# A change to a kernel

A Trainium2 kernel in raw Bass. Each change is traced through the code before it is run; then its result is given, and at the end why.

## The inputs

From the reference program:

~~~python
D_MODEL = 1024
BATCH = 1
SEQ = 512
DEPTH = 1
DEC_BATCH = 8
DEC_SEQ = 8
PAST_LEN = 4096
PAGE_SIZE = 128
D_CONV = D_MODEL // 2
CONV_W = 31
N_HEADS = 4
HEAD_DIM = D_MODEL // N_HEADS
D_MLSTM = N_HEADS * HEAD_DIM
D_FF = -(-8 * D_MODEL // (3 * 256)) * 256
CHUNK = 64
EPS = 1e-6
D_IN = 2 * D_CONV + 4 * D_MLSTM + 2 * N_HEADS + 2 * D_MODEL
kernel_name = "hybrid_conformer_mlstm_decode_step"
_drawn_inputs = setup_inputs
def setup_inputs(seed: int = 0) -> dict:
    key = jax.random.key(seed)
    ks = jax.random.split(key, 24)
    f32 = jnp.float32
    nrm = lambda k, shape, s: jax.random.normal(k, shape, f32) * s
    f_off = 2 * D_CONV + 4 * D_MLSTM + N_HEADS
    b_in = nrm(ks[5], (DEPTH, D_IN), 0.02)
    b_in = b_in.at[:, f_off:f_off + N_HEADS].add(3.0)
    return {
        "x_prompt": nrm(ks[0], (BATCH, SEQ, D_MODEL), 1.0),
        "x_sample": nrm(ks[1], (DEC_BATCH, DEC_SEQ, D_MODEL), 1.0),
        "cache_conv": nrm(ks[2], (DEPTH, DEC_BATCH, CONV_W - 1, D_CONV), 0.5),
        "state_mlstm_C": nrm(ks[3], (DEPTH, DEC_BATCH, N_HEADS, HEAD_DIM, HEAD_DIM), 0.05),
        "state_mlstm_n": nrm(ks[4], (DEPTH, DEC_BATCH, N_HEADS, HEAD_DIM), 0.1),
        "state_mlstm_m": nrm(ks[6], (DEPTH, DEC_BATCH, N_HEADS), 0.5),
        "g_mix_norm": 1.0 + nrm(ks[7], (DEPTH, D_MODEL), 0.02),
        "w_in": nrm(ks[8], (DEPTH, D_MODEL, D_IN), D_MODEL ** -0.5),
        "b_in": b_in,
        "w_dwconv": nrm(ks[9], (DEPTH, CONV_W, D_CONV), CONV_W ** -0.5),
        "b_dwconv": nrm(ks[10], (DEPTH, D_CONV), 0.02),
        "g_conv_norm": 1.0 + nrm(ks[11], (DEPTH, D_CONV), 0.02),
        "b_conv_norm": nrm(ks[12], (DEPTH, D_CONV), 0.02),
        "w_conv_out": nrm(ks[13], (DEPTH, D_CONV, D_MODEL), D_CONV ** -0.5),
        "g_mlstm_norm": 1.0 + nrm(ks[14], (DEPTH, D_MLSTM), 0.02),
        "w_out": nrm(ks[15], (DEPTH, D_MODEL, D_MODEL), D_MODEL ** -0.5),
        "g_ffn_norm": 1.0 + nrm(ks[16], (DEPTH, D_MODEL), 0.02),
        "w_ffn_in": nrm(ks[17], (DEPTH, D_MODEL, 2 * D_FF), D_MODEL ** -0.5),
        "w_ffn_out": nrm(ks[18], (DEPTH, D_FF, D_MODEL), D_FF ** -0.5),
        "g_final": 1.0 + nrm(ks[19], (D_MODEL,), 0.02),
    }
def setup_inputs(seed=0):
    import zlib
    import numpy as np
    out = dict(_drawn_inputs(seed))
    spreads = {}
    factors = {'b_dwconv': 4.055,
     'g_conv_norm': 6.853,
     'b_conv_norm': 8.0,
     'g_mlstm_norm': 8.0,
     'g_ffn_norm': 4.145,
     'g_final': 2.835}
    for name, (base, spread) in spreads.items():
        noise = np.random.default_rng([zlib.crc32(name.encode()), seed]).standard_normal(out[name].shape)
        drawn = base * np.exp(spread * noise) if base else spread * noise
        out[name] = __import__('jax').numpy.asarray(drawn.astype(out[name].dtype))
    for name, factor in factors.items():
        out[name] = (out[name] * factor).astype(out[name].dtype)
    return out
~~~

## The kernel

This version passes the check below. Parts that the changes do not touch are left out, as marked.

~~~python
from contextlib import ExitStack
import numpy as np
import concourse.bass as bass
from concourse import mybir
F32 = mybir.dt.float32
F32R = mybir.dt.float32r
ALU = mybir.AluOpType
ACT = mybir.ActivationFunctionType
P = 128
D = 1024
KT = D // P
TP, TS = 512, 64
T = TP + TS
HALF = T // 2
SB, SL = 8, 8
SG = SB // 2
GT = SG * SL
RING = 3
NH, HD = 4, 256
VE = HD + 1
NB = TP // P
DC = 512
CT = DC // P
CW = 31
PAST = CW - 1
FF = 2816
FT = FF // P
GROUPS = (8, 8, 6)
EPS = 1e-6
BIG = 1e30
U_A = 0
N_A = 2 * CT
U_B = U_A + N_A
PER_HEAD = 10
U_GA = U_B + NH * PER_HEAD
U_CO = U_GA + KT
N_CO = KT // 2
U_O = U_CO + N_CO
U_FF = U_O + KT
U_E, U_F, Q_E = [], [], []
_u, _q = U_FF, 0
for _g in GROUPS:
    U_E.append(_u)
    U_F.append(_u + 2 * _g)
    Q_E.append(_q)
    _u += 2 * _g + KT
    _q += _g
NU = _u
V_BIAS = 0
V_GMIX = U_CO
V_GFFN = V_GMIX + KT
V_GFIN = V_GFFN + KT
V_GMN = V_GFIN + KT
V_GCN = V_GMN + KT
V_BCN = V_GCN + CT
V_BDW = V_BCN + CT
V_WDW = V_BDW + CT
NV = V_WDW + CT * CW
I_G = 0
I_EM = 5
I_WS = 10
I_OFF = 15
I_WI = 21
NI = 22
OFF = {}
# ... lines 66 to 68 left out
S_USE, T_USE, I_USE, K_USE, PV_USE, CP_USE, CS_USE, N_USE, HT_USE = 0, 5, 10, 11, 13, 18, 20, 28, 29
USES = 32
READER = ["dve"] * 5 + ["act"] * (5 + 1 + 2 + 5 + 2) + ["dve"] * (8 + 1 + 3)
ACT_USES, DVE_USES = READER.count("act"), READER.count("dve")
W_OFF = [0, 512, 896, 1152, 1280]
W_COLS = 1280 + TS
Y_POOL = 3
SQ1 = KT // 2 + 1
START = 1
C_B = START + N_A // 2
C_GA = C_B + NH * PER_HEAD // 2
C_CO = C_GA + KT // 2
C_O = C_CO + N_CO // 2
# ... lines 82 to 84 left out
C_E, C_F = [], []
# ... lines 86 to 91 left out
POOL_SET = 17
DVE_HEAD_STEPS = 89
CONV_TAPS = (4, 5, 5, 5, 4, 4, 2, 2, 0, 0)
class Tally:
    def __init__(self, eng, sem):
        self.eng, self.sem, self.n, self.turn = eng, sem, 0, 0
    def on(self, ins):
        ins.then_inc(self.sem, 1)
        self.n += 1
    def settle(self, back=0):
        self.eng.wait_ge(self.sem, self.turn + (self.n - back))
    def loop(self, i, per):
        self.start, self.per, self.turn = self.n, per, i * per
    def end(self, iters):
        assert self.n - self.start == self.per, f"per iteration: {self.n - self.start}, not {self.per}"
        self.n, self.turn = self.start + iters * self.per, 0
def build(nc, xT, vecs, gate_w, gate_b, cache, w_cgcv, w_head, w_ga, w_co, w_o, w_fi, w_fo0, w_fo1, w_fo2,
          st_c, st_n, st_m, y, conv_p, conv_s, cn_p, m_p, c_s, n_s, m_s):
    with ExitStack() as ctx:
        place = [-(-nc.sbuf_base // 32) * 32]
        def sb(name, cols, dt=F32, parts=P):
            shape = [parts] + (list(cols) if isinstance(cols, (list, tuple)) else [cols])
            t = nc.alloc_sbuf_tensor_at(name, shape, dt, offset=place[0])
            place[0] += -(-4 * int(np.prod(shape[1:])) // 32) * 32
            return t
        def sem(name):
            return ctx.enter_context(nc.semaphore(name))
# ... lines 119 to 121 left out
        h_lo = sb("h_lo", [KT, T], F32R)
        raw = sb("raw", [2, KT * P])
        w_hi = sb("w_hi", [2, KT * P], F32R)
        w_lo = sb("w_lo", [2, KT * P], F32R)
        vec = sb("vec", NV)
        mean_d = sb("mean_d", P)
# ... lines 128 to 217 left out
        c_lo = sb("c_lo", [CT, T], F32R)
        m_hi = sb("m_hi", [KT, T], F32R)
        m_lo = sb("m_lo", [KT, T], F32R)
        assert place[0] <= nc.sbuf_usable_end, place[0]
        place[0] = pool_base
        hid_hi = sb("hid_hi", [8, T], F32R)
        hid_lo = sb("hid_lo", [8, T], F32R)
        assert place[0] <= head_base + 2 * CT * T * 4
        ps = ctx.enter_context(nc.psum_tensor("ps", [P, 8, 512], F32))
        def slot(s):
            return ps[:, 2 * s:2 * s + 2, 0:HALF]
        def bank(k):
            return ps[:, 4 + k % 4, :]
        def halves(t, j):
            if isinstance(j, int):
                return t[:, j, :].rearrange("p (b n) -> p b n", b=2)
            return t[:, bass.ds(j, 1), :].rearrange("p o (b n) -> p (o b) n", b=2)
        def flat(t):
            return t[:, :].rearrange("p (b n) -> p b n", b=2)
        def row(t, j):
            if isinstance(j, int):
                return t[:, j, :]
            return t[:, bass.ds(j, 1), :].rearrange("p o n -> p (o n)")
        def vcol(c, parts=P):
            return vec[0:parts, c:c + 1] if isinstance(c, int) else vec[0:parts, bass.ds(c, 1)]
        x_loaded = [sem(f"x_loaded{k}") for k in range(KT)]
        vec_loaded = sem("vec_loaded")
        gw_loaded = sem("gw_loaded")
        gb_loaded = sem("gb_loaded")
        m0_loaded = sem("m0_loaded")
        cache_loaded = sem("cache_loaded")
        n_loaded = sem("n_loaded")
        cs_loaded = sem("cs_loaded")
        raw_loaded = [sem(f"raw_loaded{s}") for s in range(2)]
        consts_ready = sem("consts_ready")
        masks_ready = sem("masks_ready")
        head_bufs_set = sem("head_bufs_set")
        hi_ready = sem("hi_ready")
        lo_ready = sem("lo_ready")
        unit_done = sem("unit_done")
        slot_read = [sem(f"slot_read{s}") for s in range(4)]
        sq_ready = sem("sq_ready")
        sq_added = sem("sq_added")
        sq_added_odd = sem("sq_added_odd")
        sum_done = sem("sum_done")
        xghi_ready = sem("xg_hi_ready")
        xglo_ready = sem("xg_lo_ready")
        hf_ready = sem("hf_ready")
        hhi_ready = sem("h_hi_ready")
        hlo_ready = sem("h_lo_ready")
        h2lo_ready = sem("ffn_input_lo_ready")
        sig_ready = sem("sigmoid_ready")
        a_ready = sem("a_ready")
        gstat_hi = sem("gstat_hi_ready")
        gstat_lo = sem("gstat_lo_ready")
        gates_done = sem("gates_done")
        gt_ready = sem("gt_ready")
        fabs_ready = sem("fabs_ready")
        ln_ready = sem("ln_ready")
        mrow_ready = sem("mrow_ready")
        exps_in = sem("exp_rows_ready")
        exps_out = sem("exps_done")
        turned = sem("cols_turned")
        negm_spread = sem("negm_spread")
        mdiag_ready = sem("mdiag_ready")
        w_ready = sem("w_ready")
        qm_ready = sem("qm_ready")
        gb_used = sem("gb_used")
        attn_ready = sem("attn_ready")
        act_read = sem("bank_read_by_act")
        dve_read = sem("bank_read_by_dve")
        wv_ready = sem("wv_ready")
        place_ready = sem("placement_ready")
        kvsplit_ready = sem("samples_kv_split")
        wvs_ready = sem("wvs_ready")
        pvhi_ready = sem("weights_and_v_hi_ready")
        pvlo_ready = sem("weights_and_v_lo_ready")
        cshi_ready = sem("old_state_hi_ready")
        cslo_ready = sem("old_state_lo_ready")
# ... lines 297 to 333 left out
        def _(sp):
            for s in (slot_read[0], slot_read[1], act_read, dve_read, gb_used, hidlo_ready, cp_free):
                sp.sem_inc(s, START)
            sp.dma_start(vec[:, :], vecs).then_inc(vec_loaded, 16)
            sp.dma_start(gw[:, :, :], gate_w).then_inc(gw_loaded, 16)
            for k in range(KT):
                sp.dma_start(x[:, k, :], xT[:, k, :]).then_inc(x_loaded[k], 16)
                if k == 0:
                    sp.dma_start(raw[:, 0, :], w_cgcv[0]).then_inc(raw_loaded[0], 16)
            sp.dma_start(raw[:, 1, :], w_cgcv[1]).then_inc(raw_loaded[1], 16)
            sp.dma_start(gb[:, :], gate_b).then_inc(gb_loaded, 16)
            sp.dma_start(m0[:, :], st_m).then_inc(m0_loaded, 16)
            sp.dma_start(a_s[:, :, :, 0:PAST], cache).then_inc(cache_loaded, 16)
            sp.dma_start(nst[:, :, :, :], st_n).then_inc(n_loaded, 16)
            def loads(base, w, count, cols=KT * P, first=0):
                with sp.Fori(first, count // 2) as i:
                    for s in range(2):
                        sp.wait_ge(lo_ready, i * 2 + (base + s - 1))
                        sp.dma_start(raw[:, s, 0:cols], w[bass.ds(i * 2 + s, 1)].rearrange("o p n -> (o p) n"))\
                          .then_inc(raw_loaded[s], 16)
            loads(U_A, w_cgcv, N_A, first=1)
# ... lines 355 to 357 left out
            for c in range(N_CO):
                sp.wait_ge(lo_ready, U_CO + c - 1)
                sp.dma_start(raw[:, c % 2, :], w_co[c]).then_inc(raw_loaded[c % 2], 16)
                for k in range(2 * c, 2 * c + 2):
                    sp.dma_start(x[:, k, :], xT[:, k, :]).then_inc(x_reloaded, 16)
            loads(U_O, w_o, KT)
            for g, w in enumerate((w_fo0, w_fo1, w_fo2)):
                loads(U_E[g], w_fi[2 * Q_E[g]:2 * (Q_E[g] + GROUPS[g])], 2 * GROUPS[g])
                loads(U_F[g], w, KT, GROUPS[g] * P)
            for n in range(KT - Y_POOL):
                sp.wait_ge(y_ready, n + 1)
# ... lines 369 to 374 left out
        def _(pool):
# ... lines 376 to 380 left out
            for k in range(1, KT, 2):
                pool.wait_ge(sq_ready, k + 1)
                if k == 1:
                    pool.tensor_copy(hf[:, 0, :], tmp[:, 1, :]).then_inc(sq_added_odd, 1)
                else:
                    pool.wait_ge(sq_added_odd, k // 2)
                    pool.tensor_tensor(hf[:, 0, :], hf[:, 0, :], tmp[:, 1, :], ALU.add).then_inc(sq_added_odd, 1)
# ... lines 388 to 399 left out
            steps.on(pool.affine_select(out=ident[:, :], in_=ident[:, :], compare_op=ALU.not_equal, fill=1.0,
                                        base=0, pattern=[[-1, P]], channel_multiplier=1))
            steps.on(pool.affine_select(out=cmask[:, :], in_=cmask[:, :], compare_op=ALU.is_ge, fill=-BIG,
                                        base=0, pattern=[[1, P]], channel_multiplier=-1))
            steps.on(pool.affine_select(out=smask[:, :], in_=smask[:, :], compare_op=ALU.is_ge, fill=-BIG,
                                        base=0, pattern=[[1, TS]], channel_multiplier=-1))
            steps.on(pool.affine_select(out=onehot[:, :], in_=onehot[:, :], compare_op=ALU.is_ge, fill=0.0,
                                        base=0, pattern=[[-SL, SB]], channel_multiplier=1))
            steps.on(pool.affine_select(out=sel[:, :, :], in_=sel[:, :, :], compare_op=ALU.is_equal, fill=0.0,
                                        base=0, pattern=[[-1, NH], [0, P]], channel_multiplier=1))
            steps.settle()
            sm = smask[:, :].rearrange("p (b j) -> p b j", b=SB)
            pool.affine_select(out=sm, in_=sm, compare_op=ALU.is_ge, fill=-BIG,
                               base=0, pattern=[[-SL, SB], [0, SL]], channel_multiplier=1).then_inc(masks_ready, 1)
            pool.affine_select(out=onehot[:, :], in_=onehot[:, :], compare_op=ALU.is_ge, fill=0.0,
                               base=SL - 1, pattern=[[SL, SB]], channel_multiplier=-1).then_inc(masks_ready, 1)
            for k in range(KT):
                pool.wait_ge(hhi_ready, k + 1)
# ... lines 418 to 436 left out
            def states(h, last=False):
# ... lines 438 to 445 left out
                                       .broadcast_to([3 * GT, SG, HD]),
                                       oh96[0:3 * GT, :].unsqueeze(2).broadcast_to([3 * GT, SG, HD]), ALU.mult)\
                        .then_inc(wvs_ready, 1)
                pool.wait_ge(act_read, h * ACT_USES + (START + ACT_USES))
                pool.dma_start(cn_p[bass.ds(h, 1)].rearrange("o p k v -> (o p) k v"), cp[:, :, :])\
                    .then_inc(cp_stored, 16)
                pool.wait_ge(dve_read, h * DVE_USES + (START + 13))
                pool.dma_start(c_s[bass.ds(h, 1)].rearrange("o p b k v -> (o p) b k v"), cs[:, :, :, :])\
                    .then_inc(cs_stored, 16)
                pool.wait_ge(cs_stored, h * 16 + 16)
                pool.wait_ge(cp_stored, h * 16 + 16)
                pool.sem_inc(cp_free, 1)
                if not last:
                    pool.dma_start(cs[:, :, :, :], st_c[bass.ds(h + 1, 1)].rearrange("o p b k v -> (o p) b k v"))\
                        .then_inc(cs_loaded, 16)
            with pool.Fori(0, NH - 1) as h:
                states(h)
            states(NH - 1, last=True)
            pool.wait_ge(dve_read, START + NH * DVE_USES)
            pool.dma_start(n_s, nnew[:, :, :, :]).then_inc(out_stored, 16)
            for j in range(CT):
                pool.wait_ge(chi_ready, j + 1)
                pool.tensor_tensor(c_lo[:, j, :], conv[:, j, :], c_hi[:, j, :].bitcast(F32), ALU.subtract)\
                    .then_inc(clo_ready, 1)
            pool.wait_ge(cp_stored, 16 * NH)
            pool.wait_ge(out_stored, 16 * 5)
            with pool.Fori(0, KT) as j:
                pool.wait_ge(mhi_ready, j + 1)
                pool.tensor_tensor(row(m_lo, j), row(merged, j), row(m_hi, j).bitcast(F32), ALU.subtract)\
                    .then_inc(mlo_ready, 1)
            pool.wait_ge(rs_ready, 3)
            for g, n in enumerate(GROUPS):
                with pool.Fori(0, n // 2) as i:
                    for s in range(2):
                        pool.wait_ge(slot_read[2 * s + 1], i + (C_E[g][2 * s + 1] + 1))
                        pool.tensor_tensor(hf[:, s, :], hf[:, s, :], rs[:, :], ALU.mult).then_inc(hid_ready, 1)
                        pool.wait_ge(hidhi_ready, i * 2 + (Q_E[g] + s + 1))
                        pool.tensor_tensor(row(hid_lo, i * 2 + s), hf[:, s, :], row(hid_hi, i * 2 + s).bitcast(F32),
                                           ALU.subtract).then_inc(hidlo_ready, 1)
            pool.wait_ge(xfin_ready, KT)
            for b in range(2):
                pool.wait_ge(rs_ready, 4 + b)
                for k in range(Y_POOL):
                    at = slice(b * HALF, (b + 1) * HALF)
                    ins = pool.tensor_tensor(x[:, k, at], x[:, k, at], rs[:, at], ALU.mult)
                    if b:
                        ins.then_inc(y_pool_ready, 1)
                    else:
                        steps.on(ins)
        @block.scalar
        def _(act):
            steps = Tally(act, act_step)
            def split_hi(pair, s, first=False):
                act.wait_ge(raw_loaded[s], pair * 16 + 16)
                if not first:
                    act.wait_ge(unit_done, pair * 2 + (s - 1))
                act.activation(w_hi[:, s, :], raw[:, s, :], ACT.Copy).then_inc(hi_ready, 1)
            act.wait_ge(consts_ready, 3)
            steps.on(act.activation(warm[:, :], eps[:, :], ACT.Copy))
            act.wait_ge(vec_loaded, 16)
            for k in range(KT):
                act.wait_ge(x_loaded[k], 16)
                act.activation(xg_hi[:, k, :], x[:, k, :], ACT.Copy, scale=vcol(V_GMIX + k)).then_inc(xghi_ready, 1)
                if k >= 2:
                    act.wait_ge(sq_added_odd if k % 2 else sq_added, k // 2)
                act.activation(tmp[:, k % 2, :], x[:, k, :], ACT.Square).then_inc(sq_ready, 1)
                if k == 1:
                    split_hi(0, 0, True)
                if k == 0:
                    act.wait_ge(gw_loaded, 16)
                    act.wait_ge(pool_step, 1)
                    for g in range(2):
                        act.activation(gstat[:, :, 64 * g:64 * g + NH], gw[:, :, NH * g:NH * g + NH], ACT.Copy)\
                            .then_inc(gstat_hi, 1)
            split_hi(0, 1, True)
            def deviation(s, done_sem, n):
                act.wait_ge(done_sem, n)
                act.activation(flat(rs), slot(s), ACT.Sqrt, bias=eps[:, :]).then_inc(slot_read[s], 1)
            def norm_hi(k):
                act.wait_ge(hf_ready, k + 1)
                act.activation(h_hi[:, k, :], hf[:, k % 2, :], ACT.Copy).then_inc(hhi_ready, 1)
            def conv_gate(pair):
                act.wait_ge(slot_read[0], pair + START + 1)
                act.activation(tmp[:, pair % 2, :], tmp[:, pair % 2, :], ACT.Sigmoid, bias=vcol(2 * pair))\
                    .then_inc(sig_ready, 1)
# ... lines 531 to 533 left out
            for g in range(2):
                act.activation(gt[:, g, :].rearrange("p (b n) -> p b n", b=2),
                               ps[64 * g + 32:64 * g + 32 + NH, 4:6, 0:HALF], ACT.Copy).then_inc(gt_ready, 1)
            split_hi(1, 0)
            conv_gate(0)
            split_hi(1, 1)
            act.wait_ge(fabs_ready, 1)
            steps.on(act.activation(ft[:, :], ft[:, :], ACT.Exp, scale=-1.0))
            steps.settle()
            act.activation(ft[:, :], ft[:, :], ACT.Ln, bias=1.0).then_inc(ln_ready, 1)
# ... lines 544 to 546 left out
            act.wait_ge(mrow_ready, 1)
            act.activation(rows[:, I_EM * P:I_EM * P + T], mrow[:, :], ACT.Exp, scale=-1.0).then_inc(exps_out, 1)
            split_hi(3, 0)
            act.wait_ge(exps_in, 1)
# ... lines 551 to 563 left out
            def keep_negm(h):
                act.wait_ge(negm_spread, h + 1)
                act.activation(halves(negm, h), slot(3 - h % 2), ACT.Copy).then_inc(slot_read[3 - h % 2], 1)
            keep_negm(0)
            split_hi(4, 1)
            for h in range(1, NH):
                keep_negm(h)
            def evac_bias(h, j, dst):
                act.wait_ge(unit_done, h * PER_HEAD + (U_B + j + 1))
                act.activation(dst, slot(j % 2), ACT.Identity, bias=vcol(h * PER_HEAD + (U_B + j)))\
                    .then_inc(slot_read[j % 2], 1)
# ... lines 575 to 577 left out
            with act.Fori(0, NH) as h:
                def hi_of(j):
                    split_hi(h * (PER_HEAD // 2) + (U_B + j + 2) // 2, j % 2)
                def use(k):
                    act.wait_ge(attn_ready, h * USES + (k + 1))
# ... lines 583 to 587 left out
                def gcol(item, parts=P):
                    return cols[0:parts, item, bass.ds(h, 1)]
# ... lines 590 to 603 left out
                def old_hi(b):
                    if b >= RING:
                        act.wait_ge(old_used, h * SB + (b - RING + 1))
                    act.activation(cs_hi[:, b % RING, :], cs[:, b, :, :].rearrange("p k v -> p (k v)"), ACT.Copy)\
                        .then_inc(cshi_ready, 1)
                act.wait_ge(cs_loaded, h * 16 + 16)
                for b in range(RING):
                    old_hi(b)
                for i in range(5):
                    use(T_USE + i)
                    n = P if i < NB else TS
                    act.activation(kvn[0:n, i, 0:2 * HD], bank(T_USE + i)[0:n, :], ACT.Copy).then_inc(act_read, 1)
                for b in range(RING, SB):
                    old_hi(b)
                use(I_USE)
                act.activation(inter_lo[0:TS, :], bank(I_USE)[TS:P, 0:HD], ACT.Copy)
                act.activation(inter[0:TS, :], bank(I_USE)[0:TS, 0:HD + SB], ACT.Copy).then_inc(act_read, 1)
                for g in range(2):
                    use(K_USE + g)
                    act.activation(stk[0:3 * GT, g, :], bank(K_USE + g)[0:3 * GT, :], ACT.Copy).then_inc(act_read, 1)
                act.wait_ge(dve_read, h * DVE_USES + (START + 5))
                act.activation(w2_hi[:, :], wts[:, 0:W_OFF[NB]], ACT.Copy).then_inc(pvhi_ready, 1)
                act.wait_ge(act_read, h * ACT_USES + (START + 5))
                act.activation(v_hi[:, :, :], kvn[:, 0:NB, HD:2 * HD + 2], ACT.Copy).then_inc(pvhi_ready, 1)
                for j in range(6, 8):
                    hi_of(j)
# ... lines 630 to 632 left out
                for i in range(5):
                    use(PV_USE + i)
                    n = P if i < NB else TS
                    act.activation(num[0:n, i, :], bank(PV_USE + i)[0:n, 0:VE], ACT.Copy).then_inc(act_read, 1)
                act.wait_ge(cp_free, h + START)
                for k in range(2):
                    use(CP_USE + k)
                    act.activation(cp[:, k, :], bank(CP_USE + k)[:, 0:VE], ACT.Copy).then_inc(act_read, 1)
                act.wait_ge(hvar_ready, h + 1)
                act.activation(small[:, 2, :], small[:, 1, :], ACT.Sqrt, bias=eps[:, :]).then_inc(hdev_ready, 1)
# ... lines 643 to 648 left out
            def ga_unit(i, s):
                split_hi(i + (U_GA + 2) // 2, s)
                act.wait_ge(unit_done, i * 2 + (U_GA + s + 1))
                act.activation(halves(ga, i * 2 + s), slot(s), ACT.Sigmoid, bias=vcol(i * 2 + (U_GA + s)))\
                    .then_inc(slot_read[s], 1)
# ... lines 654 to 665 left out
            for j in range(CT):
                if j == CT // 2:
                    ga_unit(2, 0)
                act.wait_ge(cnorm_ready, j + 1)
                act.activation(conv[:, j, :], conv[:, j, :], ACT.Silu, bias=vcol(V_BCN + j), scale=vcol(V_GCN + j))\
                    .then_inc(csilu_ready, 1)
                act.wait_ge(csilu_ready, j + 1)
                act.activation(c_hi[:, j, :], conv[:, j, :], ACT.Copy).then_inc(chi_ready, 1)
            for i, s in ((2, 1), (3, 0), (3, 1)):
                ga_unit(i, s)
            act.wait_ge(out_stored, 16 * 5)
            act.wait_ge(cp_stored, 16 * NH)
            act.wait_ge(cs_stored, 16 * NH)
            with act.Fori(0, N_CO // 2) as i:
                for p in range(2):
                    for o in range(2):
                        j = i * 4 + (2 * p + o)
                        act.wait_ge(m_ready, j + 1)
                        act.activation(row(m_hi, j), row(merged, j), ACT.Copy).then_inc(mhi_ready, 1)
                        if o == 0:
                            split_hi(i + (U_CO + 2) // 2, p)
            def squares(i, base, contents, sq_base, last=False):
                for s in range(2):
                    act.wait_ge(slot_read[s], i + (contents + 1))
                    act.wait_ge(sq_added, i * 2 + (sq_base + s - 1))
                    act.activation(tmp[:, s, :], row(x, i * 2 + s), ACT.Square).then_inc(sq_ready, 1)
                    if base == U_O:
                        act.activation(row(h_hi, i * 2 + s), row(x, i * 2 + s), ACT.Copy,
                                       scale=vcol(i * 2 + (V_GFFN + s))).then_inc(hhi_ready, 1)
                    if not last:
                        split_hi(i + (base + 2) // 2, s)
                    if base != U_O:
                        act.activation(row(x, i * 2 + s), row(x, i * 2 + s), ACT.Copy,
                                       scale=vcol(i * 2 + (V_GFIN + s))).then_inc(xfin_ready, 1)
            with act.Fori(0, KT // 2) as i:
                squares(i, U_O, C_O, SQ1)
            deviation(2, sum_done, 2)
            for g, n in enumerate(GROUPS):
                with act.Fori(0, n // 2) as i:
                    for p in range(2):
                        split_hi(i * 2 + (U_E[g] // 2 + p + 1), 0)
                        act.wait_ge(slot_read[2 * p], i + (C_E[g][2 * p] + 1))
                        act.activation(tmp[:, p, :], tmp[:, p, :], ACT.Silu).then_inc(silu_ready, 1)
                        split_hi(i * 2 + (U_E[g] // 2 + p + 1), 1)
                        act.wait_ge(hid_ready, i * 2 + (Q_E[g] + p + 1))
                        act.activation(row(hid_hi, i * 2 + p), hf[:, p, :], ACT.Copy).then_inc(hidhi_ready, 1)
                if g < len(GROUPS) - 1:
                    with act.Fori(0, KT // 2) as i:
                        for s in range(2):
                            split_hi(i + (U_F[g] + 2) // 2, s)
            with act.Fori(0, KT // 2 - 1) as i:
                squares(i, U_F[-1], C_F[-1], SQ1 + KT)
            squares(KT // 2 - 1, U_F[-1], C_F[-1], SQ1 + KT, last=True)
            deviation(2, sum_done, 3)
        @block.tensor
        def _(pe):
            def unit(u, s, w, occupied, hi, lo, nkt, ready=None):
                pe.wait_ge(lo_ready, u + 1)
                pe.wait_ge(slot_read[s], occupied)
                for k in range(nkt):
                    if ready is not None:
                        ready(k)
                    for wt, parts in ((w_hi, (hi, lo)), (w_lo, (hi,))):
                        for src in parts:
                            for b in range(2):
                                last = pe.matmul(ps[:, 2 * s + b, 0:HALF], wt[:, w, k * P:k * P + P],
                                                 src[:, k, b * HALF:b * HALF + HALF],
                                                 start=(k == 0 and wt is w_hi and src is hi),
                                                 stop=(k == nkt - 1 and wt is w_lo))
                last.then_inc(unit_done, 1)
            def mean(s, weights, src, done):
                for b in range(2):
                    last = pe.matmul(ps[:, 2 * s + b, 0:HALF], weights[:, :], src[:, b * HALF:b * HALF + HALF],
                                     start=True, stop=True)
                last.then_inc(done, 1)
            pe.wait_ge(gstat_hi, 2)
            pe.wait_ge(gstat_lo, 2)
            def gate_tile(k):
                pe.wait_ge(xglo_ready, k + 1)
                for src in (xg_hi, xg_lo):
                    for b in range(2):
                        last = pe.matmul(ps[:, 4 + b, 0:HALF], gstat[:, k, :], src[:, k, b * HALF:b * HALF + HALF],
                                         start=(k == 0 and src is xg_hi), stop=(k == KT - 1 and src is xg_lo))
                if k == KT - 1:
                    last.then_inc(gates_done, 1)
            gate_tile(0)
            gate_tile(1)
            def beside_first_unit(k):
                if k + 2 < KT:
                    gate_tile(k + 2)
                elif k == KT - 1:
                    pe.wait_ge(consts_ready, 2)
                    pe.wait_ge(sq_added, SQ1)
                    mean(3, mean_d, acc, sum_done)
# ... lines 760 to 773 left out
            for h in range(NH):
                s = 3 - h % 2
                pe.wait_ge(slot_read[s], (1 if s == 3 else 2) + h // 2)
                for b in range(2):
                    last = pe.matmul(ps[:, 2 * s + b, 0:HALF], sel[:, h, :], nrow[:, b * HALF:b * HALF + HALF],
# ... lines 779 to 783 left out
            with pe.Fori(0, NH) as h:
                def head_unit(j, beside=None):
                    unit(h * PER_HEAD + (U_B + j), j % 2, j % 2, h * (PER_HEAD // 2) + (C_B + j // 2), h_hi, h_lo, KT,
                         ready=beside)
                def use(k):
                    samples = (S_USE + 4, T_USE + 4, PV_USE + 4, HT_USE + 2)
                    if k + 1 in samples and k >= 3:
                        read(k - 3)
                    if k in samples:
                        return
                    if k == 0:
                        pe.wait_ge(act_read, h * ACT_USES + START)
                        pe.wait_ge(dve_read, h * DVE_USES + START)
                    elif k >= 4:
                        read(k - 4)
                def read(k):
                    if READER[k] == "act":
                        pe.wait_ge(act_read, h * ACT_USES + (READER[:k].count("act") + START + 1))
                    else:
                        pe.wait_ge(dve_read, h * DVE_USES + (READER[:k].count("dve") + START + 1))
                for j in range(6):
# ... lines 805 to 807 left out
                for s in range(5):
                    use(S_USE + s)
                    t0, n, rows_ = (s * P, TP - s * P, P) if s < NB else (TP, TS, TS)
                    for k in range(2):
                        last = pe.matmul(bank(S_USE + s)[0:rows_, 0:n], qkv[:, 1, k, t0:t0 + rows_],
# ... lines 813 to 816 left out
                for s in range(5):
                    use(T_USE + s)
                    n = P if s < NB else TS
                    for c in range(4):
                        last = pe.transpose(bank(T_USE + s)[0:n, c * P:c * P + P],
# ... lines 822 to 825 left out
                def old_state(b):
                    pe.wait_ge(cslo_ready, h * SB + (b + 1))
                    for src in ((cs_hi, cs_lo) if b == 0 else (cs_lo, cs_hi)):
                        n = 2 * TS if src is cs_hi else TS
                        for k in range(2):
                            last = pe.matmul(bank(I_USE)[0:n, 0:HD], qm[:, k, b * 2 * TS:b * 2 * TS + n],
                                             src[:, b % RING, k * HD:k * HD + HD], start=(b == 0 and k == 0 and n > TS),
                                             stop=(b == SB - 1 and k == 1 and n > TS))
                    last.then_inc(old_used, 1)
# ... lines 835 to 852 left out
                for t in range(5):
# ... lines 854 to 857 left out
                    if t < NB:
                        for s in range(t + 1):
# ... lines 860 to 864 left out
                            last = pe.matmul(bank(PV_USE + t)[:, 0:VE + 1], w2_lo[:, o:o + P], v_hi[:, s, :],
                                             start=False, stop=(s == t))
                    else:
                        last = pe.matmul(bank(PV_USE + t)[0:TS, 0:VE], wts[0:TS, W_OFF[NB]:W_COLS],
                                         kvn[0:TS, NB, HD:2 * HD + 1], start=True, stop=True)
# ... lines 870 to 878 left out
                def state_update(b):
                    use(CS_USE + b)
                    for k in range(2):
                        last = pe.matmul(bank(CS_USE + b)[:, k * HD:k * HD + HD],
                                         stk[0:3 * GT, b // SG, k * P:k * P + P],
                                         wvs[0:3 * GT, b, :], start=True, stop=True)
                    last.then_inc(attn_ready, 1)
# ... lines 886 to 904 left out
            def ga_unit(i, s):
                unit(i * 2 + (U_GA + s), s, s, i + C_GA, h_hi, h_lo, KT)
# ... lines 907 to 916 left out
            with pe.Fori(2, KT // 2) as i:
                for s in range(2):
                    ga_unit(i, s)
            def two_units(base, count_before, hi, lo, nkt, ready_sem, ready_base):
                with pe.Fori(0, KT // 2) as i:
                    for s in range(2):
                        unit(i * 2 + (base + s), s, s, i + count_before, hi, lo, nkt,
                             ready=(lambda k: pe.wait_ge(ready_sem, ready_base + k + 1)) if s == 0 else None)
            pe.wait_ge(clo_ready, CT)
            with pe.Fori(0, N_CO // 2) as i:
                for p in range(2):
                    pe.wait_ge(lo_ready, i * 2 + (U_CO + p + 1))
                    for o in range(2):
                        s = 2 * p + o
                        pe.wait_ge(slot_read[s], i + (C_CO, C_CO, C2_CO, C3_CO)[s])
                        for k in range(CT):
                            at = (o * CT + k) * P
                            for wt, parts in ((w_hi, (c_hi, c_lo)), (w_lo, (c_hi,))):
                                for src in parts:
                                    for b in range(2):
                                        last = pe.matmul(ps[:, 2 * s + b, 0:HALF], wt[:, p, at:at + P],
                                                         src[:, k, b * HALF:b * HALF + HALF],
                                                         start=(k == 0 and wt is w_hi and src is c_hi),
                                                         stop=(k == CT - 1 and wt is w_lo))
                        last.then_inc(unit_done if o else co_first, 1)
            two_units(U_O, C_O, m_hi, m_lo, KT, mlo_ready, 0)
            def ffn_input(k):
                if k == KT - 1:
                    pe.wait_ge(sq_added, SQ1 + KT)
                    pe.wait_ge(slot_read[2], C2_NORM)
                    mean(2, mean_d, acc, sum_done)
                pe.wait_ge(h2lo_ready, k + 1)
# ... lines 949 to 960 left out
        def _(dve):
            steps = Tally(dve, dve_step)
            def split_lo(u, s):
                dve.wait_ge(hi_ready, u + 1)
                dve.tensor_tensor(w_lo[:, s, :], raw[:, s, :], w_hi[:, s, :].bitcast(F32), ALU.subtract)\
                    .then_inc(lo_ready, 1)
            def add_square(k):
                dve.wait_ge(sq_ready, k + 1)
                if k == 0:
                    dve.tensor_copy(acc[:, :], tmp[:, 0, :]).then_inc(sq_added, 1)
                else:
                    dve.wait_ge(sq_added, k // 2)
                    dve.tensor_tensor(acc[:, :], acc[:, :], tmp[:, 0, :], ALU.add).then_inc(sq_added, 1)
            def rstd(s, contents, n):
                dve.wait_ge(slot_read[s], contents)
                dve.reciprocal(rs[:, :], rs[:, :]).then_inc(rs_ready, 1)
# ... lines 977 to 997 left out
            def scaled(u):
                dve.wait_ge(unit_done, u + 1)
                dve.tensor_tensor(halves(cvt if u % 2 else tmp, u // 2 % 2), slot(u % 2), flat(rs), ALU.mult)\
                    .then_inc(slot_read[u % 2], 1)
            def conv_input(pair):
                dve.wait_ge(slot_read[1], pair + START + 1)
                dve.wait_ge(sig_ready, pair + 1)
                v, sg, bias = cvt[:, pair % 2, :], tmp[:, pair % 2, :], vcol(2 * pair + 1)
                dve.scalar_tensor_tensor(a_p[:, pair, PAST:PAST + TP], v[:, 0:TP], bias, sg[:, 0:TP],
                                         ALU.add, ALU.mult).then_inc(a_ready, 1)
                per_sample = [t[:, TP:T].rearrange("p (b n) -> p b n", b=SB) for t in (v, sg)]
                dve.scalar_tensor_tensor(a_s[:, pair, :, PAST:PAST + SL], per_sample[0], bias, per_sample[1],
                                         ALU.add, ALU.mult).then_inc(a_ready, 1)
            def normalised(k):
                if k >= 2:
                    dve.wait_ge(hlo_ready, k - 1)
                dve.scalar_tensor_tensor(hf[:, k % 2, :], x[:, k, :], vcol(V_GMIX + k), rs[:, :], ALU.mult, ALU.mult)\
                    .then_inc(hf_ready, 1)
# ... lines 1016 to 1067 left out
            def total(t):
                return ft[:, t * P + P - 1:t * P + P]
            def item(n):
                return rows[:, n * P:n * P + P]
# ... lines 1072 to 1083 left out
            def per_sample(t):
                return t.rearrange("p (b j) -> p b j", b=SB)
            def spread(t):
                return t.unsqueeze(2).broadcast_to([NH, SB, SL])
# ... lines 1088 to 1128 left out
            with dve.Fori(0, NH) as h:
                steps.loop(h, DVE_HEAD_STEPS)
                tap = [0]
                def lo_of(j):
                    split_lo(h * PER_HEAD + (U_B + j + 2), j % 2)
                    taps(j)
                def taps(j):
                    for _ in range(CONV_TAPS[j]):
                        conv_tap(tap[0])
                        tap[0] += 1
                def conv_tap(w):
                    out = row(conv, h)
                    wcol = vcol(h * CW + (V_WDW + w))
                    outs = (out[:, 0:TP], out[:, TP:T].rearrange("p (b j) -> p b j", b=SB))
                    ins = (row(a_p, h)[:, w:w + TP],
                           a_s[:, bass.ds(h, 1), :, w:w + SL].rearrange("p o b n -> p (o b) n"))
                    for o, a in zip(outs, ins):
                        if w == 0:
                            steps.on(dve.tensor_scalar(o, a, wcol, vcol(h + V_BDW), ALU.mult, ALU.add))
                        else:
                            steps.settle(back=1)
                            steps.on(dve.scalar_tensor_tensor(o, a, wcol, o, ALU.mult, ALU.add))
                def use(k):
                    dve.wait_ge(attn_ready, h * USES + (k + 1))
                def evacuated(s, n):
                    dve.wait_ge(slot_read[s], h * (PER_HEAD // 2) + (C_B + n))
                def hcol(item, parts=P):
                    return cols[0:parts, item, bass.ds(h, 1)]
# ... lines 1157 to 1167 left out
                def alone(part, k):
                    return qm[:, k, :].rearrange("p (b t) -> p b t", b=SB)[:, :, part * TS:part * TS + SL]
# ... lines 1170 to 1178 left out
                for s in range(5):
                    use(S_USE + s)
                    dve.wait_ge(w_ready, h * 11 + (4, 7, 9, 10, 11)[s])
                    parts, o, n = (P, W_OFF[s], TP - s * P) if s < NB else (TS, W_OFF[s], TS)
                    dve.tensor_tensor(wts[0:parts, o:o + n], bank(S_USE + s)[0:parts, 0:n], wts[0:parts, o:o + n],
                                      ALU.mult).then_inc(dve_read, 1)
# ... lines 1185 to 1266 left out
                for v in range(2):
# ... lines 1268 to 1270 left out
                    if v:
                        ins.then_inc(dve_read, 1)
                    else:
                        steps.on(ins)
                steps.end(NH)
# ... lines 1276 to 1284 left out
            dve.wait_ge(cdev_ready, CT)
            dve.sem_inc(slot_read[2], 1)
            dve.wait_ge(csq_ready, 1)
            dve.tensor_copy(acc[:, :], tmp[:, 0, :]).then_inc(csq_added, 1)
# ... lines 1289 to 1291 left out
                dve.tensor_tensor(acc[:, :], acc[:, :], tmp[:, j % 2, :], ALU.add).then_inc(csq_added, 1)
            split_lo(U_GA + 3, 1)
            split_lo(U_GA + 4, 0)
            rstd(3, C3_CO, 2)
            dve.wait_ge(rs_ready, 2)
            for j in range(CT):
                dve.tensor_tensor(conv[:, j, :], conv[:, j, :], rs[:, :], ALU.mult).then_inc(cnorm_ready, 1)
            split_lo(U_GA + 5, 1)
            with dve.Fori(2, KT // 2) as i:
                for s in range(2):
                    split_lo(i * 2 + (U_GA + s + 2), s)
            dve.wait_ge(dve_read, START + NH * DVE_USES)
            dve.wait_ge(slot_read[0], C_CO)
            dve.wait_ge(slot_read[1], C_CO)
            with dve.Fori(0, N_CO // 2) as i:
                for p in range(2):
                    for o in range(2):
                        s, j = 2 * p + o, i * 4 + (2 * p + o)
                        dve.wait_ge(unit_done if o else co_first, i * 2 + ((U_CO if o else 0) + p + 1))
                        g = halves(ga, j)
                        dve.tensor_tensor(g, slot(s), g, ALU.mult).then_inc(slot_read[s], 1)
                        dve.wait_ge(slot_read[s], i + ((C_CO, C_CO, C2_CO, C3_CO)[s] + 1))
                        m = row(merged, j)
                        dve.tensor_tensor(m, m, row(ga, j), ALU.add).then_inc(m_ready, 1)
                    split_lo(i * 2 + (U_CO + p + 2), p)
            def add_units(i, base, contents, sq_base=None, last=False):
                for s in range(2):
                    dve.wait_ge(unit_done, i * 2 + (base + s + 1))
                    xs = halves(x, i * 2 + s)
                    dve.tensor_tensor(xs, slot(s), xs, ALU.add).then_inc(slot_read[s], 1)
                    if sq_base is not None:
                        dve.wait_ge(sq_ready, i * 2 + (sq_base + s + 1))
                        dve.wait_ge(sq_added, i * 2 + (sq_base - KT + SQ1 + s))
                        dve.tensor_tensor(acc[:, :], acc[:, :], tmp[:, s, :], ALU.add).then_inc(sq_added, 1)
                    if base == U_O:
                        dve.wait_ge(hhi_ready, i * 2 + (KT + s + 1))
                        dve.scalar_tensor_tensor(row(h_lo, i * 2 + s), row(x, i * 2 + s), vcol(i * 2 + (V_GFFN + s)),
                                                 row(h_hi, i * 2 + s).bitcast(F32), ALU.mult, ALU.subtract)\
                            .then_inc(h2lo_ready, 1)
                    if not last:
                        split_lo(i * 2 + (base + s + 2), s)
            dve.wait_ge(x_reloaded, 16 * KT)
            dve.wait_ge(cstat_done, 2)
            dve.memset(acc[:, :], 0.0).then_inc(acc_zero, 1)
            dve.wait_ge(acc_zero, 1)
            with dve.Fori(0, KT // 2) as i:
                add_units(i, U_O, C_O, KT)
            def hidden(g, i, p):
                split_lo(i * 4 + (U_E[g] + 2 * p + 2), 0)
                if g == 0 and p == 0 and isinstance(i, int):
                    rstd(2, C2_NORM + 1, 3)
                    dve.wait_ge(rs_ready, 3)
                dve.wait_ge(unit_done, i * 4 + (U_E[g] + 2 * p + 1))
                dve.tensor_tensor(halves(tmp, p), slot(2 * p), flat(rs), ALU.mult).then_inc(slot_read[2 * p], 1)
                dve.wait_ge(silu_ready, i * 2 + (Q_E[g] + p + 1))
                dve.wait_ge(hidlo_ready, i * 2 + (START + Q_E[g]))
                dve.wait_ge(unit_done, i * 4 + (U_E[g] + 2 * p + 2))
                dve.tensor_tensor(halves(hf, p), slot(2 * p + 1), halves(tmp, p), ALU.mult)\
                    .then_inc(slot_read[2 * p + 1], 1)
                split_lo(i * 4 + (U_E[g] + 2 * p + 3), 1)
            for g, n in enumerate(GROUPS):
                if g == 0:
                    for p in range(2):
                        hidden(0, 0, p)
                    dve.memset(acc[:, :], 0.0).then_inc(acc_zero, 1)
                    dve.wait_ge(acc_zero, 2)
                with dve.Fori(1 if g == 0 else 0, n // 2) as i:
                    for p in range(2):
                        hidden(g, i, p)
                if g < len(GROUPS) - 1:
                    with dve.Fori(0, KT // 2) as i:
                        add_units(i, U_F[g], C_F[g])
            with dve.Fori(0, KT // 2 - 1) as i:
                add_units(i, U_F[-1], C_F[-1], 2 * KT)
            add_units(KT // 2 - 1, U_F[-1], C_F[-1], 2 * KT, last=True)
            dve.wait_ge(slot_read[2], C2_END + 1)
            for b in range(2):
                half = rs[:, b * HALF:(b + 1) * HALF]
                dve.reciprocal(half, half).then_inc(rs_ready, 1)
# ... lines 1371 to 1374 left out
def kernel(**inputs):
# ... lines 1376 to 1378 left out
    def blocks(w):
        k, n = w.shape[0] // P, w.shape[1] // P
        return w.reshape(k, P, n, P).transpose(2, 1, 0, 3).reshape(n, P, k * P)
    def per_tile(v):
        return v.reshape(-1, P).T
    w_in, b_in = a["w_in"][0], a["b_in"][0]
    sizes = [DC, DC] + [NH * HD] * 4 + [NH, NH, D, D]
    at = np.cumsum([0] + sizes)
    cut = [slice(int(at[i]), int(at[i + 1])) for i in range(len(sizes))]
    wb = {n: blocks(w_in[:, cut[i]]) for n, i in zip("cv cg q k v og ga gb".split(), (0, 1, 2, 3, 4, 5, 8, 9))}
    bb = {n: b_in[cut[i]].reshape(-1, P) for n, i in zip("cv cg q k v og ga gb".split(), (0, 1, 2, 3, 4, 5, 8, 9))}
    def heads(d):
        return np.concatenate([d[n][2 * h:2 * h + 2] for h in range(NH) for n in ("q", "k", "v", "og", "gb")])
    def pairs(p, q):
        return np.stack([p, q], 1).reshape((-1,) + p.shape[1:])
# ... lines 1394 to 1402 left out
    ins = {
# ... lines 1404 to 1412 left out
        "w_o": blocks(a["w_out"][0]),
        "w_fi": pairs(wfi[:FT], wfi[FT:]),
        "w_fo0": blocks(wfo[rows_of[0]:rows_of[1]]),
        "w_fo1": blocks(wfo[rows_of[1]:rows_of[2]]),
        "w_fo2": blocks(wfo[rows_of[2]:rows_of[3]]),
        "st_c": a["state_mlstm_C"][0].reshape(SB, NH, HD, 2, P).transpose(1, 4, 0, 3, 2),
# ... lines 1419 to 1427 left out
    args = [nc.dram_tensor(k, v.shape, F32, kind="ExternalInput").ap() for k, v in ins.items()]
    args += [nc.dram_tensor(f"{k}_out", v, F32, kind="ExternalOutput").ap() for k, v in outs.items()]
# ... lines 1430 to 1444 left out
~~~

## The check

Each version is built for the chip and then run in the instruction-level simulator with its race detector on. The run must end, and the outputs must be finite and agree with the reference within bounds. A version can fail by a data race, a semaphore race, a deadlock, NaN or inf, wrong values, a read of memory that it has not written, or a refusal by the build. The simulator fills memory that was never written with NaN and refuses most reads of bytes that still belong to an earlier tile.

## Change 1, to the kernel above

~~~diff
--- before.py
+++ after.py
@@ -254,6 +254,8 @@
         head_bufs_set = sem("head_bufs_set")
         hi_ready = sem("hi_ready")
         lo_ready = sem("lo_ready")
+        neg_ready = sem("negated_hi_ready")
+        lo_landed = sem("lo_landed")
         unit_done = sem("unit_done")
         slot_read = [sem(f"slot_read{s}") for s in range(4)]
         sq_ready = sem("sq_ready")
@@ -482,6 +484,16 @@
                         pool.wait_ge(hidhi_ready, i * 2 + (Q_E[g] + s + 1))
                         pool.tensor_tensor(row(hid_lo, i * 2 + s), hf[:, s, :], row(hid_hi, i * 2 + s).bitcast(F32),
                                            ALU.subtract).then_inc(hidlo_ready, 1)
+                def add_raw(at, s, of):
+                    pool.wait_ge(neg_ready, at + (s + 1))
+                    pool.dma_start(w_lo[:, s, :], of, accum_op=ALU.add).then_inc(lo_landed, 16)
+                for n in range(KT if g < 2 else 0):
+                    beyond = n + 2 - KT
+                    if g == 0:
+                        of = raw[:, n % 2, :]
+                    else:
+                        of = w_fo1[n + 2] if beyond < 0 else w_fi[2 * Q_E[2] + beyond]
+                    add_raw(g * KT + n - n % 2, n % 2, of)
             pool.wait_ge(xfin_ready, KT)
             for b in range(2):
                 pool.wait_ge(rs_ready, 4 + b)
@@ -713,6 +725,7 @@
                     with act.Fori(0, KT // 2) as i:
                         for s in range(2):
                             split_hi(i + (U_F[g] + 2) // 2, s)
+                            act.activation(w_lo[:, s, :], raw[:, s, :], ACT.Copy, scale=-1.0).then_inc(neg_ready, 1)
             with act.Fori(0, KT // 2 - 1) as i:
                 squares(i, U_F[-1], C_F[-1], SQ1 + KT)
             squares(KT // 2 - 1, U_F[-1], C_F[-1], SQ1 + KT, last=True)
@@ -1328,7 +1341,10 @@
                         dve.scalar_tensor_tensor(row(h_lo, i * 2 + s), row(x, i * 2 + s), vcol(i * 2 + (V_GFFN + s)),
                                                  row(h_hi, i * 2 + s).bitcast(F32), ALU.mult, ALU.subtract)\
                             .then_inc(h2lo_ready, 1)
-                    if not last:
+                    if base in U_F[:2]:
+                        dve.wait_ge(lo_landed, i * 32 + (16 * KT * U_F.index(base) + 16 * s + 16))
+                        dve.sem_inc(lo_ready, 1)
+                    elif not last:
                         split_lo(i * 2 + (base + s + 2), s)
             dve.wait_ge(x_reloaded, 16 * KT)
             dve.wait_ge(cstat_done, 2)
~~~

### Trace

1. The hunks, in order:
 - Two new semaphores, `neg_ready` and `lo_landed`.
 - GpSimd: after each hidden group `g` = 0, 1, eight accumulating DMAs into `w_lo[:, s, :]`, source `raw` (g = 0), `w_fo1` or `w_fi` (g = 1), each adding 16 to `lo_landed`.
 - ScalarE: in the `U_F[0]` and `U_F[1]` loops, after each `split_hi`, a copy of `-raw` into `w_lo[:, s, :]` that adds 1 to `neg_ready`.
 - VectorE: in `add_units` for those two bases, `split_lo` becomes a wait on `lo_landed` and `dve.sem_inc(lo_ready, 1)`.

2. Unit numbers. `U_B` = 8, `U_GA` = 48, `U_CO` = 56, `U_O` = 60, `U_FF` = 68. Hence `U_E` = 68, 92, 116, `U_F` = 84, 108, 128 and `Q_E` = 0, 8, 16. In `U_F[0]`, trip n prepares unit 86+n in slot n%2: n = 0 gives 86, n = 3 gives 89, n = 7 gives 93. Units 92 and 93 are the first two of `U_E[1]`, as in the replaced `split_lo(i * 2 + (base + s + 2), s)`.

3. Do the values agree? `w_lo` is F32R, so `Copy` with `scale=-1.0` leaves minus the rounded raw, which is minus `w_hi`, and adding raw gives `raw - w_hi`. For g = 1 and n = 0, unit 110 is `w_fo1[2]`; n = 5 gives `w_fo1[7]`; n = 6 and 7 give `w_fi[32]` and `w_fi[33]`, units 116 and 117, which SP loads from `w_fi[2 * Q_E[2]:...]`. Each block is [128, 1024], like `w_lo[:, s, :]`. The values agree.

4. Is the DMA legal? It is issued from GpSimd, and its destination is F32R with an F32 source. The Trainium skill's DMA page ties both accumulation and a cast to SWDGE, which GpSimd issues, and says a float32r destination always casts. No operand is in PSUM. Nothing here shows a refusal.

5. Is `w_lo[s]` free when ScalarE writes `-raw`? For n = 0, `split_hi(43, 0)` waits for `unit_done` >= 85, so unit 84, the last reader of slot 0, is finished. For n = 7, `split_hi(46, 1)` waits for 92, so unit 91 is finished. The new copy follows on the same FIFO engine. The overwrite is ordered.

6. Is raw overwritten too early? SP loads unit u after `lo_ready` >= u-1, which counts the low half of unit u-2. That increment now follows the landing of its DMA, and the DMA follows `neg_ready`, after both ScalarE reads of raw. For g = 1 the DMA reads DRAM, which is an input. This holds provided that `lo_landed` truly shows the matching landing.

7. Does PE see `w_hi`? `split_hi` and the negation run in that order on ScalarE, whose queue is strict FIFO; the negation's completion reaches PE through `neg_ready`, the DMA, `lo_landed` and `lo_ready`. The passing code uses the same shape with `inter_lo` and `inter`, where one later increment covers both. The chain holds with the same proviso.

8. Counts. `neg_ready` must reach g*8+n+1; `add_raw` waits for `at + s + 1` with at = 8g+n-n%2, the same number: 1 at first, 4 for n = 3, 16 at the end. VectorE waits for `i * 32 + 128g + 16s + 16`: 16, 64 at n = 3, and 256 last. The totals match.

9. Can it deadlock? GpSimd's adds for n = 7 need unit 91 done. That unit needs hidden data already produced and the landed add of n = 5. After the adds GpSimd enters the next hidden group, whose first units 92 and 93 have their adds issued. ScalarE, SP and PE advance in the same unit order. No cycle appears.

10. Can two adds be in flight at once on `lo_landed`? GpSimd issues add n after `neg_ready` only and never waits for a landing. Add 0 needs unit 84 done. Add 1 needs negation 2, hence `split_hi(43, 1)`: raw for unit 87 loaded, which needs `lo_ready` >= 86, and `unit_done` >= 86, unit 85 finished. Unit 85's low half comes from the ordinary `split_lo` in `hidden`, so nothing in that chain waits for add 0 to land.

11. Follow it on. With adds 0 and 1 both flying, VectorE's `dve.wait_ge(lo_landed, 16)` is meant for add 0. The DMA page says 16 SDMA engines post their increments independently, and it warns that with two DMAs on one semaphore the first threshold can be met by the second one's early completions. Eight engines of add 0 plus eight of add 1 make 16 while slot 0 is incomplete. `lo_ready` would then become 87 and PE would read `w_lo[:, 0, :]` under the DMA.

12. Does the overlap vanish in the middle? Add 2 needs unit 86 done, which needs the wait at 16, so add 0 is meant to be over. Add 1 is required only by unit 87, so adds 1 and 2 can overlap, and the wait at 32 has the same ambiguity. It recurs along both loops. Other streams differ: `raw_loaded` has one semaphore per slot and a reload waits for consumption; `x_reloaded` is waited for only at its total.

13. The neighbour of the first `sem_inc`. Before `U_F[0]` VectorE issues `split_lo(85, 1)`, incrementing `lo_ready` on completion. Then `add_units` waits for unit 84, adds, waits for `lo_landed` >= 16 and runs `dve.sem_inc(lo_ready, 1)`. Before that `sem_inc`, nothing on VectorE waits for the completion of `split_lo(85)` itself. The PSUM page says that sequencer semaphore operations are no completion signal for earlier engine work. So PE's wait for 86 could be met by the wrong increment. DMA latency makes this unlikely in time, but no wait orders it.

14. After the loops, `hidden(1, 0, 0)` runs `split_lo(94, 0)` after `hi_ready` >= 95, which follows `unit_done` >= 93. Unit 92 has then finished slot 0, and its DMA landed earlier if step 11's wait was sound. No new fault there.

15. Weighing. Values, indices, legality and progress come out right. The remaining weakness is ordering by count: `lo_landed` serves two slots whose adds may be in flight together, and its intermediate thresholds can be met by either. This ranks first, ahead of the boundary `sem_inc`, which points the same way. A torn read would only follow from it. A pass would need the detector to take same-queue DMA completions as ordered. The forecast is a semaphore race on `lo_landed`.

Verdict before the run: it fails with a semaphore race (chance of passing: 30 in 100).

### Result

The version failed with a semaphore race.

~~~text
SemaphoreRace: DVE (I-6693) increments semaphore 121:lo_ready from 86 to 87 and is not ordered after SP (I-6953)'s wait for it >= 86, which can be met by DVE (I-6668) (incremented it to 86) and also by this update: on hardware the wait may pass after either.
~~~

## Trying a fix

Step 13 found it: the message's 86-to-87 update is `dve.sem_inc(lo_ready, 1)`, while I-6668 is `split_lo(85, 1)`, whose completion the sequencer never awaits. The repair supplies that wait. Steps 10 to 12 name the same missing order on `lo_landed`; waiting after each add mends it.

~~~diff
--- before.py
+++ after.py
@@ -488,4 +488,5 @@
                     pool.wait_ge(neg_ready, at + (s + 1))
                     pool.dma_start(w_lo[:, s, :], of, accum_op=ALU.add).then_inc(lo_landed, 16)
+                    pool.wait_ge(lo_landed, 16 * (at + s + 1))
                 for n in range(KT if g < 2 else 0):
                     beyond = n + 2 - KT
@@ -1344,4 +1345,5 @@
                     if base in U_F[:2]:
                         dve.wait_ge(lo_landed, i * 32 + (16 * KT * U_F.index(base) + 16 * s + 16))
+                        dve.wait_ge(lo_ready, i * 2 + (base + s + 2))
                         dve.sem_inc(lo_ready, 1)
                     elif not last:
~~~

The new VectorE wait asks for 86 before the first increment and 110 before the first of `U_F[1]`; both counts are already due, so it cannot block. GpSimd asks for 16 to 256, each reached by the adds already issued, so no two adds overlap. The remaining risk is a data race over the accumulating DMA's bytes or its values in F32R, which the first message could have hidden. Chance of passing: 82 in 100.

The patched version passed the check.

The pass confirms that the first `sem_inc` lacked an order: with the new `lo_ready` wait the message is gone. That wait cures. `pool.wait_ge(lo_landed, 16 * (at + s + 1))` was not tested alone, so the pass does not prove that fault; it also orders more than needed, giving up the overlap of adds in different slots. One `lo_landed` semaphore per slot, with VectorE's waits counted per slot, would keep it. The patched version was not run on a chip.

## Why change 1 failed

The deciding rule: for a `>=` wait, an increment that it did not count but that could meet it in place of a counted one must be ordered after that wait or after the increments it counted. The Trainium skill's PSUM page adds that sequencer semaphore operations do not wait for earlier engine work to complete. Before the change, each of these increments was attached to a VectorE instruction on that strict FIFO queue.

A chip lacks the order too, but the long chain through unit 84 and the DMA makes harm there uncertain (not run).

The trace in hindsight. The outcome was reached by a wrong main cause: step 15 said "a semaphore race on `lo_landed`", while the message names `lo_ready`. Step 13 held the real fault, down to the count of 86, naming PE's wait where the message has SP's. Step 15's "ahead of the boundary `sem_inc`" is false in rank. Its condition for a pass, that the detector takes same-queue DMA completions as ordered, would not have been enough: the boundary fault alone fails the version. Step 6 is false at this boundary: raw of unit 87 waits for the low half of unit 85, which is an ordinary `split_lo` and no DMA, and even a sound `lo_landed` does not keep the next `sem_inc` from supplying 86, so its proviso was not enough. The counts in steps 2 and 8 hold. The overlap of adds 0 and 1 in steps 10 to 12 follows from the waits and the DMA page, but no message confirms it. The patched version has neither fault: add 1 is issued only after add 0 has landed.

To carry over. When some increments of a counting semaphore move from engine instructions to a bare `sem_inc`, check at each boundary that the first `sem_inc` is ordered after the last engine increment, for example by a wait for its count, or else after every wait that this last increment was meant to meet.
